# A change to a kernel

A Trainium2 kernel in Tile for eight cores. Each change is traced through the code before it is run; then its result is given, and at the end why.

## The inputs

From the reference program:

~~~python
D_MODEL = 1024
BATCH = 1
SEQ = 1024
DEPTH = 1
DEC_BATCH = 1
DEC_SEQ = 512
PAST_LEN = 128
M_HEADS = 4
M_HEAD_DIM = 256
M_WIDTH = M_HEADS * M_HEAD_DIM
M_CHUNK = 128
M_CONV = 3
A_PATTERNS = ((128, 1), (512, 4), (2048, 16))
N_GROUPS = 3
A_HEADS = 8
A_HEAD_DIM = 64
A_WIDTH = A_HEADS * A_HEAD_DIM
A_QBLOCK = 64
N_BUCKETS = 32
MAX_DISTANCE = 1024
EPS = 1e-6
N_BRANCHES = 2
IN_SPLITS = (2 * M_WIDTH, M_WIDTH, M_WIDTH, M_WIDTH, 2 * M_HEADS, 2 * M_HEADS,
             3 * N_GROUPS * A_WIDTH, A_WIDTH, N_BRANCHES * D_MODEL)
IN_COLS = sum(IN_SPLITS)
kernel_name = "hybrid_mlstm_dilated_attn_encoder"
_drawn_inputs = setup_float32
def setup_float32(seed: int = 0) -> dict:
    key = jax.random.key(0)
    ks = jax.random.split(key, 14)
    f32 = jnp.float32
    nrm = lambda k_, shape: jax.random.normal(k_, shape, f32)
    return {
        "x_prompt": nrm(ks[0], (BATCH, SEQ, D_MODEL)),
        "x_sample": nrm(ks[1], (DEC_BATCH, DEC_SEQ, D_MODEL)),
        "pre_norm_w": 1.0 + 0.1 * nrm(ks[2], (DEPTH, D_MODEL)),
        "w_in": nrm(ks[3], (DEPTH, D_MODEL, IN_COLS)) * D_MODEL ** -0.5,
        "m_conv_w": nrm(ks[4], (DEPTH, M_CONV, 2 * M_WIDTH)) * M_CONV ** -0.5,
        "m_conv_b": 0.01 * nrm(ks[5], (DEPTH, 2 * M_WIDTH)),
        "m_igate_b": 0.1 * nrm(ks[6], (DEPTH, 2, M_HEADS)),
        "m_fgate_b": jnp.linspace(3.0, 6.0, M_HEADS, dtype=f32)[None, None, :] + 0.1 * nrm(ks[7], (DEPTH, 2, M_HEADS)),
        "m_head_norm_w": 1.0 + 0.1 * nrm(ks[8], (DEPTH, M_HEADS, M_HEAD_DIM)),
        "w_proj_m": nrm(ks[9], (DEPTH, M_WIDTH, D_MODEL)) * M_WIDTH ** -0.5,
        "w_proj_a": nrm(ks[10], (DEPTH, A_WIDTH, D_MODEL)) * A_WIDTH ** -0.5,
        "w_out": nrm(ks[11], (DEPTH, D_MODEL, D_MODEL)) * D_MODEL ** -0.5,
        "post_norm_w": 1.0 + 0.1 * nrm(ks[12], (DEPTH, D_MODEL)),
        "rel_bias_table": 0.5 * nrm(ks[13], (N_BUCKETS, N_GROUPS, A_HEADS)),
    }
def setup_float32(seed=0):
    import zlib
    import numpy as np
    out = dict(_drawn_inputs(seed))
    spreads = {}
    factors = {'m_conv_b': 8.0, 'm_igate_b': 42.989}
    for name, (base, spread) in spreads.items():
        noise = np.random.default_rng([zlib.crc32(name.encode()), seed]).standard_normal(out[name].shape)
        drawn = base * np.exp(spread * noise) if base else spread * noise
        out[name] = __import__('jax').numpy.asarray(drawn.astype(out[name].dtype))
    for name, factor in factors.items():
        out[name] = (out[name] * factor).astype(out[name].dtype)
    return out
def setup_inputs():
    return {k: jnp.asarray(v).astype(jnp.bfloat16) for k, v in setup_float32(0).items()}
~~~

## The kernel

This version passes the check below. Parts that the changes do not touch are left out, as marked.

~~~python
import functools
import math
import ml_dtypes
import numpy as np
import concourse.bass as bass
from concourse import mybir
from concourse.kernels.custom_comms.operand import DstId, remote_transfer
from concourse.libnrt import PhysicalAddress, get_dma_mask_from_physical, logical_to_physical_core_id
from concourse.masks import make_identity
F32 = mybir.dt.float32
BF = mybir.dt.bfloat16
AF = mybir.ActivationFunctionType
ALU = mybir.AluOpType
AX = mybir.AxisListType
NEG = -1.0e30
EPS = 1e-6
RG = [list(range(8))]
def input_shard_spec():
    return {}
def _bucket(rel):
    nb, exact, md = 16, 8, 1024
    n = np.abs(rel)
    large = exact + (np.log(np.maximum(n, 1) / exact) / math.log(md / exact) * (nb - exact)).astype(np.int32)
    large = np.minimum(large, nb - 1)
    return (rel > 0).astype(np.int32) * nb + np.where(n < exact, n, large)
BT = [(0, -64, 1, 1), (0, 64, 1, 1), (1, 0, 1, 4), (1, -128, 1, 4), (1, 128, 1, 4), (2, 0, 2, 16), (2, 0, 4, 16)]
def _onehot():
    oh = np.zeros((33, 7 * 256), np.float32)
    for i, (g, shift, sp, dil) in enumerate(BT):
        for u in range(255):
            d = 127 - u + shift
            if d % sp == 0 and abs(d // sp) <= 64:
                oh[int(_bucket(np.array(d // sp * dil))), i * 256 + u] = 1.0
            else:
                oh[32, i * 256 + u] = NEG
    return oh
BQ_TYPES = (0, 1, 2, 4, 3, 2, 5, 6)
@functools.cache
def _pair_plan(slot):
    phys = [logical_to_physical_core_id(lg, slot, trn_type="TRN2") for lg in range(128)]
    out = {}
    for lg, ps in enumerate(phys):
        pd = phys[lg ^ 1]
        out[ps] = (pd, get_dma_mask_from_physical(ps, pd))
    return out
@functools.cache
def _gather_plan(slot):
    phys = [logical_to_physical_core_id(lg, slot, trn_type="TRN2") for lg in range(128)]
    out = {}
    for lg, ps in enumerate(phys):
        first = lg - lg % 8
        masks = [get_dma_mask_from_physical(phys[first + r], phys[first]) for r in range(8)]
        out[ps] = (lg % 8, phys[first], masks[lg % 8], sum(bin(m).count("1") for m in masks))
    return out
def sl(base, n, st):
    return slice(base, base + (n - 1) * st + 1, st)
def kernel(tc, ins, outs):
    nc = tc.nc
    pid = nc.partition_id()
    hd = pid // 2
    xp, xs_, w = ins["x_prompt"], ins["x_sample"], ins["w_in"]
# ... lines 62 to 64 left out
    with es:
        P = es.enter_context(tc.sbuf_pool(name="sb", bufs=1))
        R1 = es.enter_context(tc.sbuf_pool(name="r1", bufs=1))
        R2 = es.enter_context(tc.sbuf_pool(name="r2", bufs=1))
        R3 = es.enter_context(tc.sbuf_pool(name="r3", bufs=1))
        W2 = es.enter_context(tc.sbuf_pool(name="wk", bufs=2))
        PS = es.enter_context(tc.psum_pool(name="ps", bufs=1))
        def psum(tag, shape=(128, 512), dt=F32, bufs=None):
            return PS.tile(list(shape), dt, tag=tag, bufs=bufs, name="ps_" + tag)
        acc = lambda shape=(128, 512), dt=F32: psum("acc", shape, dt, 2)
        gen = lambda shape=(128, 512), dt=F32: psum("gen", shape, dt, 4)
        pop = lambda shape=(128, 512), dt=F32: psum("po", shape, dt, 2)
        hmp = gen
        x3 = [R2.tile([128, 4, 1024], BF, name=f"x3_{g}", offset=8192 * g) for g in range(3)]
        def loadx(g):
            src = (xp[0, 512 * g:512 * g + 512, :] if g < 2 else xs_[0, :, :]).rearrange("(b p) d -> p b d", p=128)
            for b in range(4):
                nc.sync.dma_start(out=x3[g][:, b, :], in_=src[:, b, :])
        loadx(0)
        wvm = P.tile([128, 8, 132], BF, name="wvm", tag="wvm")
        nc.sync.dma_start(out=wvm[:, :, 0:128], in_=wk[:, :, bass.ds(pid * 128 + 2048, 128)])
        wif = P.tile([128, 8, 16], BF, name="wif")
        nc.sync.dma_start(out=wif[:], in_=wk[:, :, 5120:5136])
        loadx(1)
        wqm = R3.tile([128, 8, 2, 128], BF, name="wqm", offset=12320)
# ... lines 90 to 93 left out
        wqkA = P.tile([128, 8, 6, 64], BF, name="wqkA", tag="wqkA")
# ... lines 95 to 97 left out
        wvA = P.tile([128, 8, 4, 64], BF, name="wvA", tag="wvA")
        for i, c0 in enumerate((9744, 5136 + 6 * 512, 5136 + 7 * 512, 5136 + 8 * 512)):
            nc.sync.dma_start(out=wvA[:, :, i, :], in_=wk[:, :, bass.ds(pid * 64 + c0, 64)])
        wgo = P.tile([128, 8, 4, 128], BF, name="wgo", tag="wgo")
        for i, c0 in enumerate((3072, 4096, 10256, 11280)):
            nc.sync.dma_start(out=wgo[:, :, i, :], in_=wk[:, :, bass.ds(pid * 128 + c0, 128)])
        prewb = P.tile([128, 8], BF, name="prewb")
# ... lines 105 to 118 left out
        ident = P.tile([128, 128], BF, name="ident")
        nc.scalar.dma_start(out=ident[:], in_=identd[:, :])
        cstf = P.tile([128, 3, 128], F32, name="cstf")
        nc.scalar.dma_start(out=cstf[:].rearrange("p a b -> p (a b)"), in_=cstd[:, :])
        identf = cstf[:, 2, :]
        Jm = P.tile([128, 4, 128], BF, name="Jm")
        nc.scalar.dma_start(out=Jm[:].rearrange("p a b -> p (a b)"), in_=cb3d[:, :])
        J = Jm[:, 0, :]
        mask = Jm[:, 1:3, :]
        S2 = Jm[:, 3, 0:64]
        nhalf = P.tile([128, 16], F32, name="nhalf")
        nc.gpsimd.memset(nhalf[:], -0.5)
        prew = P.tile([128, 8], F32, name="prew")
        nc.vector.tensor_copy(prew[:], prewb[:])
        qkT = P.tile([65, 6, 1536], BF, name="qkT", tag="qkT")
# ... lines 134 to 136 left out
        xT = R1.tile([128, 8, 1536], BF, name="xT", offset=0)
        ss = P.tile([128, 12], F32, name="ss")
        rst = P.tile([128, 12], F32, name="rst")
        vaug = P.tile([128, 12, 130], BF, name="vaug")
        nc.gpsimd.memset(vaug[:, :, 128:130], 1.0)
        IFt = P.tile([128, 12, 4], F32, name="IFt")
        ones1 = P.tile([1, 128], F32, name="ones1")
        onesc = P.tile([128, 1], F32, name="onesc")
        OFF = (1, 513, 1027)
        pre = R3.tile([128, 2, 1540], BF, name="pre", offset=0)
        c1 = R3.tile([128, 2, 1536], BF, name="c1", offset=6176)
        def proj(wt, g, M=128):
            ps = acc()
            for k in range(8):
                nc.tensor.matmul(ps[0:M, :], lhsT=wt(k), rhs=xT[:, k, g * 512:(g + 1) * 512], start=k == 0, stop=k == 7)
            return ps
        def xnorm(g):
            for h2 in range(2):
                ts = slice(4 * g + 2 * h2, 4 * g + 2 * h2 + 2)
                for b in (2 * h2, 2 * h2 + 1):
                    t = 4 * g + b
                    jk = W2.tile([128, 1024], BF, name="junk", tag="tf", bufs=3)
# ... lines 159 to 176 left out
        def vif(g):
            for t0, n in ((4 * g, 3), (4 * g + 3, 1)):
                ps = acc((128, 3, 132))
                for j in range(n):
                    t = t0 + j
                    for k in range(8):
                        nc.tensor.matmul(ps[:, j, :], lhsT=xT[:, k, t * 128:(t + 1) * 128], rhs=wvm[:, k, :], start=k == 0, stop=k == 7)
                nc.scalar.copy(vaug[:, t0:t0 + n, 0:128], ps[:, 0:n, 0:128])
                nc.vector.tensor_tensor(IFt[:, t0:t0 + n, :], ps[:, 0:n, 128:132], gbb[:].unsqueeze(1).to_broadcast([128, n, 4]), ALU.add)
        def qkm(g):
            for i in range(2):
                ps = proj(lambda k: wqm[:, k, i, :], g)
                nc.vector.tensor_copy(pre[:, i, OFF[g]:OFF[g] + 512], ps[:])
                nc.scalar.activation(c1[:, i, g * 512:(g + 1) * 512], ps[:], AF.Identity, scale=cw[:, i, 1:2], bias=cb[:, i:i + 1])
        xnorm(0)
        gbb = P.tile([128, 4], BF, name="gbb")
        cw = P.tile([128, 2, 3], F32, name="cw")
        cb = P.tile([128, 2], F32, name="cb")
# ... lines 195 to 199 left out
        tab = P.tile([33, 3], BF, name="tab")
        nc.vector.memset(tab[32:33, :], 1.0)
        nc.gpsimd.dma_start(out=tab[0:32, :], in_=ins["rel_bias_table"][:, :, bass.ds(pid, 1)])
        hw = P.tile([128, 1], F32, name="hw")
# ... lines 204 to 206 left out
        ohb = P.tile([33, 1792], BF, name="ohb", tag="ohb")
# ... lines 208 to 221 left out
        qkx = [P.tile([128, 2, 1536], BF, name=f"qkx{i}", tag=f"qkx{i}") for i in range(2)]
        mine, oth = qkx
        for i in (1, 0):
            for s0, n, o in ((0, 1024, 1), (1024, 512, 1027)):
                t0 = W2.tile([128, 1024], BF, name="cv0", tag="tf", bufs=3)
                t2 = W2.tile([128, 1024], BF, name="cv2", tag="tf", bufs=3)
# ... lines 228 to 243 left out
        LI = P.tile([128, 64], F32, name="LI")
        LF = P.tile([128, 64], F32, name="LF")
# ... lines 246 to 249 left out
        ab = P.tile([128, 2, 12], F32, name="ab")
# ... lines 251 to 259 left out
        Bc = P.tile([128, 64], F32, name="Bc")
        nc.vector.tensor_copy(Bc[:], psb[:, 0:64])
        A = P.tile([128, 64], F32, name="A")
# ... lines 263 to 265 left out
        Ar = P.tile([64, 128], F32, name="Ar")
        nc.vector.tensor_copy(Ar[:], psr[:])
        G = P.tile([64, 128], F32, name="G")
        nc.vector.tensor_tensor_scan(G[0:32, :], Ar[0:32, :], Ar[0:32, :], -3e38, ALU.max, ALU.max)
        nc.vector.tensor_tensor_scan(G[32:64, ::-1], Ar[32:64, ::-1], Ar[32:64, ::-1], -3e38, ALU.max, ALU.max)
        Gl = P.tile([64, 1], F32, name="Gl")
# ... lines 272 to 276 left out
        gl = P.tile([1, 2, 64], F32, name="gl")
        nc.vector.tensor_copy(gl[:], psl[0:1, :, :])
        mn = P.tile([1, 64], F32, name="mn")
        mr = P.tile([1, 2, 64], F32, name="mr")
# ... lines 281 to 292 left out
        mb = P.tile([128, 2, 64], F32, name="mb")
        nc.vector.tensor_copy(mb[:].rearrange("p a b -> p (a b)"), psm[:, 0:128])
        mc = P.tile([64, 1], F32, name="mc")
        nc.vector.tensor_copy(mc[:], psm[0:64, 128:129])
        M = P.tile([64, 128], F32, name="M")
        nc.vector.tensor_scalar(M[:], G[:], mc[:], None, ALU.max)
        NW = P.tile([128, 128], BF, name="NW")
# ... lines 300 to 303 left out
        ex = P.tile([128, 4, 64], F32, name="ex")
# ... lines 305 to 312 left out
        A16 = P.tile([128, 64], F32, name="A16")
        nc.vector.tensor_scalar(A16[:], A[:], -LN16, None, ALU.add)
        vu = P.tile([128, 12, 2, 130], BF, name="vu", tag="vu")
# ... lines 316 to 319 left out
        E = R2.tile([128, 12, 2, 128], BF, name="E", offset=9728)
        for g in range(3):
            for d in range(2):
                ps = hmp((128, 4, 128))
                for j in range(4):
                    c = 32 * d + 4 * g + j
                    nc.tensor.matmul(ps[:, j, :], lhsT=S2[:, c:c + 1].to_broadcast([128, 128]), rhs=NW[:], start=True, stop=False)
                    nc.tensor.matmul(ps[:, j, :], lhsT=ident[:], rhs=mask[:, d, :], start=False, stop=True)
                for j in range(4):
                    c = 32 * d + 4 * g + j
                    nc.scalar.activation(E[:, 4 * g + j, d, :], ps[:, j, :], AF.Exp, bias=A16[:, c:c + 1])
        for a in range(3):
            for g in range(3):
                ps = proj(lambda k: wqkA[:, k, 2 * a:2 * a + 2, :].rearrange("p a b -> p (a b)"), g)
                nc.scalar.activation(qT[0:64, a, g * 512:(g + 1) * 512], ps[0:64, :], AF.Copy, scale=0.125)
                nc.vector.tensor_copy(kT[0:64, a, g * 512:(g + 1) * 512], ps[64:128, :])
        frd = nc.dram_tensor("frd", [2048], BF)
        frow = R3.tile([1, 1792], BF, name="frow", offset=0)
        for a, b, g in ((0, 512, 0), (512, 1024, 1), (1024, 1280, 1), (1280, 1792, 2)):
            ps = gen()
            nc.tensor.matmul(ps[0:1, 0:b - a], lhsT=tab[:, g:g + 1], rhs=ohb[:, a:b], start=True, stop=True)
            nc.scalar.copy(frow[:, a:b], ps[0:1, 0:b - a])
        nc.scalar.dma_start(out=frd[0:1792].unsqueeze(0), in_=frow[:])
        Bf = P.tile([128, 7, 128], BF, name="Bf")
        nc.scalar.dma_start(out=Bf[:], in_=bass.AP(tensor=frd, offset=0, ap=[[1, 128], [256, 7], [1, 128]]))
        BQ = P.tile([128, 8, 128], BF, name="BQ", tag="BQ")
        for h4 in range(2):
            ps = gen((128, 4, 128))
            for j in range(4):
                nc.tensor.matmul(ps[:, j, :], lhsT=Bf[:, BQ_TYPES[h4 * 4 + j], :], rhs=J, start=True, stop=True)
            nc.scalar.copy(BQ[:, h4 * 4:h4 * 4 + 4, :], ps[:])
        BQf = BQ[:].rearrange("p a b -> p (a b)")
        mg = P.tile([128, 36], BF, name="mg")
        colinfo = []
        maxq = []
        def maxitem(*a):
            maxq.append((len(colinfo), *a))
            colinfo.append((a[1], a[2], a[0]))
        def domax(col, g, qb, st, kb, n, b0):
            ps = gen((128, 256))
            nc.tensor.matmul(ps[:, 0:n], lhsT=qT[0:64, g, sl(qb, 128, st)], rhs=kT[0:64, g, sl(kb, n, st)], start=True, stop=True)
            jk = W2.tile([128, 256], BF, name="mxj")
            nc.vector.tensor_tensor_reduce(jk[:, 0:n], ps[:, 0:n], BQf[:, b0:b0 + n], 1.0, -3e38, ALU.add, ALU.max, mg[:, col:col + 1])
        for s0, n in ((0, 1024), (1024, 512)):
            nb = n // 128
            for q in range(nb):
                lo, hi = (64 if q == 0 else 0), (192 if q == nb - 1 else 256)
                maxitem(0, s0 + 128 * q, 1, s0 + 128 * q - 64 + lo, hi - lo, lo)
            if n == 1024:
                for r in range(4):
                    for i in range(2):
                        maxitem(1, r + 512 * i, 4, r, 256, 256 if i == 0 else 512)
                for r in range(8):
                    maxitem(2, r, 8, r, 128, 768)
            else:
                for r in range(4):
                    maxitem(1, s0 + r, 4, s0 + r, 128, 256)
                for r in range(4):
                    maxitem(2, s0 + r, 4, s0 + r, 128, 896)
        def maxrows(rg):
            t0 = rg * 512
            prev = None
            for g in range(3):
                ps = gen()
                for c, (base, st, cg) in enumerate(colinfo):
                    if cg != g or (base >= 1024) != (rg == 2):
                        continue
                    last = base + 127 * st
                    if last < t0 or base >= t0 + 512:
                        continue
                    i0 = 0 if base >= t0 else (t0 - base + st - 1) // st
                    i1 = min(128, (t0 + 511 - base) // st + 1)
                    nc.tensor.matmul(ps[0:1, sl(base + i0 * st - t0, i1 - i0, st)], lhsT=mg[:, c:c + 1], rhs=ident[:, i0:i1], start=True, stop=True)
                cur = W2.tile([1, 512], BF, name="mrow", tag="to")
                if prev is None:
                    nc.scalar.copy(cur[:], ps[0:1, :])
                else:
                    nc.vector.tensor_tensor(cur[:], ps[0:1, :], prev[:], ALU.max)
                prev = cur
            nc.vector.tensor_scalar(qT[64:65, :, t0:t0 + 512], prev[:].unsqueeze(1).to_broadcast([1, 3, 512]), -1.0, None, ALU.mult)
        vt = []
        vidx = {}
        def addv(key, base, st, n):
            vidx[key] = len(vt)
            vt.append((key[0], base, st, n))
        for s0, n in ((0, 1024), (1024, 512)):
            for j in range(n // 128 + 1):
                lo = max(0, 128 * j - 64)
                hi = min(n, 128 * j + 64)
                addv((0, s0, j), s0 + lo, 1, hi - lo)
        for r in range(4):
# ... lines 411 to 417 left out
        NV = len(vt)
        V = R2.tile([128, NV, 128], BF, name="V", offset=0)
        nc.gpsimd.memset(V[:, :, 64:128], 2.0)
        azs = P.tile([64, 1536], BF, name="azs", tag="azs")
        v0T = R3.tile([64, 1536], BF, name="v0T", offset=6176)
        def azv(g):
            cs = slice(g * 512, (g + 1) * 512)
            ps = proj(lambda k: wvA[:, k, 0:2, :].rearrange("p a b -> p (a b)"), g)
            nc.scalar.copy(v0T[:, cs], ps[64:128, :])
            ta = W2.tile([64, 512], BF, name="ta", tag="ta")
            nc.scalar.activation(ta[:], ps[0:64, :], AF.Tanh, scale=0.5)
            nc.vector.scalar_tensor_tensor(azs[:, cs], ta[:], 1.0, ps[0:64, :], ALU.add, ALU.mult)
        g0full = [i for i in range(NV) if vt[i][0] == 0 and vt[i][3] == 128]
        g0half = [i for i in range(NV) if vt[i][0] == 0 and vt[i][3] == 64]
        def vevac(ids, rows, ps):
            j = 0
            while j < len(ids):
                e = j + 1
                while e < len(ids) and ids[e] == ids[e - 1] + 1:
                    e += 1
                nc.vector.tensor_copy(V[0:rows, ids[j]:ids[e - 1] + 1, 0:64], ps[0:rows, j:e, :])
                j = e
        def g0v():
            for ids, rows in ((g0full, 128), (g0half, 64)):
                ps = gen((128, 16, 64), BF)
                for j, i in enumerate(ids):
                    nc.tensor.transpose(ps[0:rows, j, :], v0T[:, sl(vt[i][1], rows, 1)], ident[0:64, 0:64])
                vevac(ids, rows, ps)
        rest = [i for i in range(NV) if vt[i][0] > 0]
        def vrest(a):
            ids = rest[a:a + 8]
            ps = acc((128, 8, 64))
            for j, i in enumerate(ids):
                g, base, st, n = vt[i]
                for k in range(8):
                    nc.tensor.matmul(ps[:, j, :], lhsT=xT[:, k, sl(base, n, st)], rhs=wvA[:, k, 1 + g, :], start=k == 0, stop=k == 7)
            vevac(ids, 128, ps)
        qc = lambda kk, cs: qkx[kk][:, 0, cs]
        kc = lambda kk, cs: qkx[kk][:, 1, cs]
        kt = R2.tile([128, 12, 2, 128], BF, name="kt", offset=9728 + 6144)
        for c2 in range(6):
# ... lines 459 to 464 left out
        Pm = P.tile([128, 12, 2, 128], BF, name="Pm")
        for c4 in range(3):
# ... lines 467 to 472 left out
            sc = W2.tile([128, 4, 128], BF, name="sc", tag="to")
# ... lines 474 to 476 left out
        hsum = P.tile([128, 12, 128], F32, name="hsum")
        hss = [P.tile([128, n], F32, name=f"hss{n}") for n in (8, 4)]
        written = set()
        C32, Cb = {}, {}
        def step(cpair, first, last):
            nm = W2.tile([128, 2, 130], F32, name="nm")
            for d, c in enumerate(cpair):
                col = 32 * d + c
                cs = slice(c * 128, (c + 1) * 128)
                ps = hmp((128, 2, 130))
                nc.tensor.matmul(ps[:, 0, :], lhsT=Pm[:, c, d, :], rhs=vaug[:, c, :], start=True, stop=True)
                if first:
                    nc.scalar.copy(nm[:, d, :], ps[:, 0, :])
                else:
                    for j in range(2):
                        nc.tensor.matmul(ps[:, 1, :], lhsT=qc(j, cs), rhs=Cb[d][:, j, :], start=j == 0, stop=j == 1)
                    wc = W2.tile([128, 130], F32, name="wc")
                    nc.scalar.activation(wc[:], ps[:, 1, :], AF.Copy, scale=ex[:, 3, col:col + 1])
                    nc.vector.tensor_tensor(nm[:, d, :], ps[:, 0, :], wc[:], ALU.add)
                if not last:
                    pc = hmp((128, 2, 130))
                    for j in range(2):
                        nc.tensor.matmul(pc[:, j, :], lhsT=kt[:, c, j, :], rhs=vu[:, c, d, :], start=True, stop=True)
                    cn = W2.tile([128, 2, 130], F32, name=f"C{d}")
                    cbn = W2.tile([128, 2, 130], BF, name=f"Cb{d}")
                    if first:
                        nc.vector.tensor_copy(cn[:], pc[:])
                    else:
                        nc.vector.scalar_tensor_tensor(cn[:], C32[d][:], ex[:, 1, col:col + 1], pc[:], ALU.mult, ALU.add)
                    nc.scalar.copy(cbn[:], cn[:])
                    C32[d], Cb[d] = cn, cbn
            f_, b_ = cpair
            thr = ex[:, 2, sl(f_, 2, 32 + b_ - f_)]
            rd = W2.tile([128, 2], F32, name="rd")
            nc.vector.scalar_tensor_tensor(rd[:], nm[:, :, 128], -1.0, thr, ALU.mult, ALU.max)
            nc.vector.tensor_tensor(rd[:], nm[:, :, 128], rd[:], ALU.max)
            nc.vector.reciprocal(rd[:], rd[:])
            for d, c in enumerate(cpair):
                if c not in written:
                    nc.vector.tensor_scalar(hsum[:, c, :], nm[:, d, 0:128], rd[:, d:d + 1], None, ALU.mult)
                    written.add(c)
                else:
                    nc.vector.scalar_tensor_tensor(hsum[:, c, :], nm[:, d, 0:128], rd[:, d:d + 1], hsum[:, c, :], ALU.mult, ALU.add)
                    jk = W2.tile([128, 128], BF, name="hjunk")
                    nc.scalar.activation(jk[:], hsum[:, c, :], AF.Square, accum_out=hss[c // 8][:, c % 8:c % 8 + 1])
        steps = [((c0 + s_, c0 + n - 1 - s_), s_ == 0, s_ == n - 1) for c0, n in ((0, 8), (8, 4)) for s_ in range(n)]
        GT = [P.tile([128, 8, 2, 128], BF, name="GTp"), P.tile([128, 8, 2, 64], BF, name="GTs")]
        YA = P.tile([64, 8, 192], BF, name="YA", tag="YA")
        def slotview(t, g):
            return t[:, 4 * g:4 * g + 4, 0:128] if g < 2 else t[:, :, 128:192]
        def pv_(ap, g):
            return ap.rearrange("p (a b) -> p a b", a=4 if g < 2 else 8)
        po = {}
        kq = []
        def kmajor(*a):
            kq.append((dokm, a))
        def dokm(batch, rows, bts):
            nb_ = len(batch)
            ps = gen((128, 4, 128))
            for i, (g, kb, kst, vi, qb, qs) in enumerate(batch):
                nc.tensor.matmul(ps[0:rows, i, :], lhsT=kT[0:65, g, sl(kb, rows, kst)], rhs=qT[0:65, g, sl(qb, 128, qs)], start=True, stop=False)
                bt, j0 = bts[i]
                nc.tensor.matmul(ps[0:rows, i, :], lhsT=J[:, j0:j0 + rows], rhs=Bf[:, bt, :], start=False, stop=True)
            pt = W2.tile([128, 4, 128], BF, name="pt", bufs=3)
            nc.scalar.activation(pt[0:rows, 0:nb_, :], ps[0:rows, 0:nb_, :], AF.Exp)
            for i, (g, kb, kst, vi, qb, qs) in enumerate(batch):
                for i0, i1 in ([(0, 64), (64, 128)] if qs == 8 else [(0, 128)]):
                    t = qb + i0 * qs
                    rg = t // 512
                    nc.tensor.matmul(po[rg][:, sl(t - rg * 512, i1 - i0, qs)], lhsT=V[0:rows, vi, :], rhs=pt[0:rows, i, i0:i1],
                                     start=rg in startset, stop=False, skip_group_check=True)
                    startset.discard(rg)
        startset = set()
        def openpo(rgs):
            for rg in rgs:
                po[rg] = pop()
                startset.add(rg)
        def closepo(rgs):
            for g in rgs:
                row = W2.tile([1, 512], F32, name="drow", tag="tf", bufs=3)
                nc.scalar.copy(row[:], po[g][64:65, :])
                psd = gen((128, 4))
                for q_ in range(4):
                    nc.tensor.matmul(psd[:, q_:q_ + 1], lhsT=row[:, q_ * 128:(q_ + 1) * 128], rhs=ones1[:, 0:1], start=True, stop=True)
                rdc = W2.tile([128, 4], F32, name="rdc")
                rdh = W2.tile([128, 2, 4], BF, name="rdh")
# ... lines 563 to 565 left out
                psr_ = gen()
                for q_ in range(4):
                    for h2 in range(2):
                        nc.tensor.matmul(psr_[0:64, q_ * 128:(q_ + 1) * 128], lhsT=rdh[:, h2, q_:q_ + 1].to_broadcast([128, 64]), rhs=ident[:], start=h2 == 0, stop=h2 == 1)
                azr = W2.tile([64, 512], BF, name="azr", tag="ta")
                nc.vector.tensor_tensor(azr[:], psr_[0:64, :], azs[:, g * 512:(g + 1) * 512], ALU.mult)
                nc.vector.tensor_tensor(slotview(YA, g), pv_(po[g][0:64, :], g), pv_(azr[:], g), ALU.mult)
        for s0, n in ((0, 1024), (1024, 512)):
            nb = n // 128
            rgs = [0, 1] if n == 1024 else [2]
            kq.append((openpo, (rgs,)))
            for a in range(0, nb - 1, 4):
                bl = [(0, s0 + 128 * q + 64, 1, vidx[(0, s0, q + 1)], s0 + 128 * q, 1) for q in range(a, min(a + 4, nb - 1))]
                kmajor(bl, 128, [(1, 0)] * len(bl))
            ql = nb - 1
            kmajor([(0, s0 + n - 64, 1, vidx[(0, s0, nb)], s0 + 128 * ql, 1), (0, s0, 1, vidx[(0, s0, 0)], s0, 1)], 64, [(1, 0), (0, 64)])
            for a in range(1, nb, 4):
                bl = [(0, s0 + 128 * q - 64, 1, vidx[(0, s0, q)], s0 + 128 * q, 1) for q in range(a, min(a + 4, nb))]
                kmajor(bl, 128, [(0, 0)] * len(bl))
            if n == 1024:
                for r in range(4):
                    bl, bt = [], []
                    for i in range(2):
                        for j in range(2):
                            bl.append((1, r + 512 * j, 4, vidx[(1, 0, r, j)], r + 512 * i, 4))
                            bt.append((2 + (0 if i == j else (1 if j < i else 2)), 0))
                    kmajor(bl, 128, bt)
                for r0 in (0, 4):
                    kmajor([(2, r, 8, vidx[(2, 0, r)], r, 8) for r in range(r0, r0 + 4)], 128, [(5, 0)] * 4)
            else:
                kmajor([(1, s0 + r, 4, vidx[(1, s0, r, 0)], s0 + r, 4) for r in range(4)], 128, [(2, 0)] * 4)
                kmajor([(2, s0 + r, 4, vidx[(2, s0, r)], s0 + r, 4) for r in range(4)], 128, [(6, 0)] * 4)
            kq.append((closepo, (rgs,)))
        def exch(dst, src, pat, rep):
            with tc.collective(replica_groups=RG, shared_outs=[dst], sems=1) as cc:
                (rv,) = cc.sems
                inc = cc.remote_dma_broadcast_einops(dst, src, remote_sem=rv, **{("repeat" if rep else "rearrange"): pat})
                cc.wait_inc(rv, inc, acquire=[dst])
        oz = P.tile([128, 1536], BF, name="oz", tag="ohb")
        YM = [P.tile([128, 8, 128], BF, name="YMp", tag="wvm"), P.tile([128, 8, 64], BF, name="YMs")]
        def ozu(g):
            cs = slice(g * 512, (g + 1) * 512)
            ps = proj(lambda k: wgo[:, k, 0, :], g)
            to = W2.tile([128, 512], BF, name="to")
            nc.scalar.activation(to[:], ps[:], AF.Tanh, scale=0.5)
            nc.vector.tensor_scalar(to[:], to[:], 1.0, hw[:], ALU.add, ALU.mult)
            ps = proj(lambda k: wgo[:, k, 1, :], g)
            tz = W2.tile([128, 512], BF, name="tz")
            nc.scalar.activation(tz[:], ps[:], AF.Tanh, scale=0.5)
            nc.vector.scalar_tensor_tensor(tz[:], tz[:], 1.0, ps[:], ALU.add, ALU.mult)
            nc.vector.tensor_tensor(oz[:, cs], to[:], tz[:], ALU.mult)
        YMv = lambda g: YM[0][:, 4 * g:4 * g + 4, :] if g < 2 else YM[1][:]
        def hnorm(g):
            cs = slice(g * 512, (g + 1) * 512)
            ps = gen((128, 4, 128), BF)
            for j in range(4):
                c = 4 * g + j
                hn = W2.tile([128, 128], BF, name="hn")
                nc.vector.tensor_scalar(hn[:], hsum[:, c, :], hrs[:, c:c + 1], None, ALU.mult)
                nc.tensor.transpose(ps[:, j, :], hn[:], ident[:])
            nc.vector.tensor_tensor(YMv(g), pv_(ps[:].rearrange("p a b -> p (a b)"), g), pv_(oz[:, cs], g), ALU.mult)
        fill = [lambda g=g: azv(g) for g in range(3)] + [g0v] + [lambda a=a: vrest(a) for a in range(0, len(rest), 8)]
        nfill = len(fill)
        for i, it in enumerate(maxq):
            domax(*it)
            if i % 5 == 4 and fill:
                fill.pop(0)()
            if i == 23:
                maxrows(0)
                maxrows(1)
        while fill:
            fill.pop(0)()
        maxrows(2)
        GR = [P.tile([128, 8, 2, 128], BF, name="GRp"), P.tile([128, 8, 2, 64], BF, name="GRs", tag="BQ")]
        wpa = P.tile([128, 4, 1024], BF, name="wpa", tag="wqkA")
        nc.sync.dma_start(out=wpa[:], in_=ins["w_proj_a"][0, :, :].rearrange("(r p) d -> p r d", p=128))
        wpm = R3.tile([128, 8, 1024], BF, name="wpm", offset=0)
        nc.sync.dma_start(out=wpm[:], in_=ins["w_proj_m"][0, :, :].rearrange("(r p) d -> p r d", p=128))
        fin = P.tile([128, 3, 1024], BF, name="fin", tag="vu")
        xo, xo2, pw = fin[:, 0, :], fin[0:64, 1, :], fin[:, 2, :]
        nc.sync.dma_start(out=xo, in_=xp[0, bass.ds(pid * 128, 128), :])
        nc.sync.dma_start(out=xo2, in_=xs_[0, bass.ds(pid * 64, 64), :])
        nc.sync.dma_start(out=pw, in_=ins["post_norm_w"][0, :].partition_broadcast(128))
        def gates(g):
            t = GT[0] if g < 2 else GT[1]
            for i in range(2):
                ps = proj(lambda k: wgo[:, k, 2 + i, :], g)
                dst = t[:, 4 * g:4 * g + 4, i, :] if g < 2 else t[:, :, i, :]
                nc.scalar.activation(dst, pv_(ps[:], g), AF.Tanh, scale=0.5)
        mg2 = [P.tile([128, 8, n], BF, name=f"mg2_{n}", tag="azs" if n == 128 else "ohm") for n in (128, 64)]
        def pa(pi, t0, n):
            per = 512 // n
            for j0 in range(0, 8, per):
                ps = acc((128, per, n))
                for j in range(j0, j0 + per):
                    for r in range(4):
                        nc.tensor.matmul(ps[:, j - j0, :], lhsT=wpa[:, r, j * 128:(j + 1) * 128], rhs=YAr[:, 2 * r, t0:t0 + n], start=r == 0, stop=r == 3)
                nc.vector.scalar_tensor_tensor(mg2[pi][:, j0:j0 + per, :], GR[pi][:, j0:j0 + per, 1, :], 1.0, ps[:], ALU.add, ALU.mult)
        def pm(pi, n):
            per = 512 // n
            for j0 in range(0, 8, per):
                ps = acc((128, per, n))
                for j in range(j0, j0 + per):
                    for r in range(8):
                        nc.tensor.matmul(ps[:, j - j0, :], lhsT=wpm[:, r, j * 128:(j + 1) * 128], rhs=YMr[pi][:, r, :], start=r == 0, stop=r == 7)
                tm = W2.tile([128, per, n], BF, name="tm", tag="tz")
                nc.vector.scalar_tensor_tensor(tm[:], GR[pi][:, j0:j0 + per, 0, :], 1.0, ps[:], ALU.add, ALU.mult)
                nc.vector.tensor_tensor(mg2[pi][:, j0:j0 + per, :], mg2[pi][:, j0:j0 + per, :], tm[:], ALU.add)
        def wout(pi, n, xr, yt):
            pss = []
            fs = W2.tile([128, 2], F32, name="fs")
            for hf in range(2):
                ps = pop()
                for j in range(8):
                    nc.tensor.matmul(ps[0:n, :], lhsT=mg2[pi][:, j, :], rhs=wo[:, j, hf * 512:(hf + 1) * 512], start=j == 0, stop=j == 7)
                jk = W2.tile([128, 512], BF, name="fjunk", tag="ta")
                nc.scalar.activation(jk[0:n, :], ps[0:n, :], AF.Square, accum_out=fs[0:n, hf:hf + 1])
                pss.append(ps)
            rs = W2.tile([128, 1], F32, name="frs")
            nc.vector.tensor_tensor(rs[0:n, :], fs[0:n, 0:1], fs[0:n, 1:2], ALU.add)
            nc.vector.tensor_scalar(rs[0:n, :], rs[0:n, :], 1.0 / 1024, 4 * EPS, ALU.mult, ALU.add)
            nc.gpsimd.tensor_tensor(rs[0:n, :], rs[0:n, :], nhalf[0:n, 0:1], ALU.pow)
            t0_ = W2.tile([128, 512], BF, name="tf0", tag="to")
            t1_ = W2.tile([128, 512], BF, name="tf1", tag="to")
            nc.scalar.activation(t0_[0:n, :], pss[0][0:n, :], AF.Copy, scale=rs[0:n, :])
            nc.vector.scalar_tensor_tensor(t1_[0:n, :], pss[1][0:n, :], rs[0:n, :], pw[0:n, 512:1024], ALU.mult, ALU.mult)
            nc.vector.tensor_tensor(yt[:, 512:1024], t1_[0:n, :], xr[:, 512:1024], ALU.add)
            nc.vector.tensor_tensor(t0_[0:n, :], t0_[0:n, :], pw[0:n, 0:512], ALU.mult)
            nc.vector.tensor_tensor(yt[:, 0:512], t0_[0:n, :], xr[:, 0:512], ALU.add)
        yo = P.tile([128, 1024], BF, name="yo", tag="qkx1")
        yo2 = P.tile([64, 1024], BF, name="yo2", tag="qkx0")
        ya = R2.tile([128, 8, 1024], BF, name="ya", offset=6144)
        ya2 = P.tile([128, 4, 1024], BF, name="ya2", tag="wgo")
        def gather0(dst, src, slot):
            same = _gather_plan(0) == _gather_plan(1)
            with tc.collective(replica_groups=RG, shared_outs=[dst], sems=2) as cc:
                passed = cc.remote_sem_update_broadcast(cc.sems[1]).ins
                for arm in tc.SwitchCoreId([mybir.EngineType.Pool], n=128 if same else 512):
                    rank, pd, em, tot = _gather_plan(arm.node_id_4 & 1)[arm.pa.phys]
                    pa_ = PhysicalAddress.from_phys(pd)
                    cc.remote_dma_fused([remote_transfer(dst_ids=[DstId(rid=pa_.rid, pnc=pa_.pnc)], dma_engine_mask=em,
                                                         remote_sem=cc.sems[0].sem, src=src, dst=slot(dst, rank))])
                    if rank == 0:
                        cc.wait_inc(cc.sems[0], tot, acquire=[dst])
                cc.wait_inc(cc.sems[1], passed.remote_sem_inc(), acquire=[dst])
        hsa = [P.tile([128, 8, n], F32, name=f"hsa{n}") for n in (8, 4)]
        hrs = P.tile([128, 12], F32, name="hrs")
        YAr = P.tile([128, 8, 192], BF, name="YAr")
        YMr = [P.tile([128, 8, n], BF, name=f"YMr{n}", tag=f"YMr{n}") for n in (128, 64)]
        gx = lambda pi: exch(GR[pi][:].rearrange("p s a b -> p s (a b)"), GT[pi][:].rearrange("p s a b -> p s (a b)"), "R p S f -> S p R f", False)
        ymx = lambda pi: exch(YMr[pi][:], YM[pi][:], "R p S f -> S p R f", False)
        def hsx(pi):
            cs = slice(0, 8) if pi == 0 else slice(8, 12)
            exch(hsa[pi][:], hss[pi][:], "R p f -> S p R f", True)
            nc.vector.tensor_reduce(hrs[:, cs], hsa[pi][:, bass.ds(hd * 2, 2), :].rearrange("p a c -> p c a"), AX.X, ALU.add)
            nc.gpsimd.tensor_scalar(hrs[:, cs], hrs[:, cs], 16.0 / 256, 16 * EPS, ALU.mult, ALU.add)
            nc.gpsimd.tensor_tensor(hrs[:, cs], hrs[:, cs], nhalf[:, 0:8 if pi == 0 else 4], ALU.pow)
        def yax():
            exch(YAr[0:64, :, :], YA[:], "R p S f -> S p R f", False)
            nc.vector.tensor_copy(YAr[64:128, 0:8:2, :], YAr[0:64, 1:8:2, :])
        def loadwo():
            nc.sync.dma_start(out=wo[:], in_=ins["w_out"][0, :, :].rearrange("(r p) d -> p r d", p=128))
        def store(q_, eng, dst, src):
            for arm in tc.SwitchCoreId([eng], n=128 if _gather_plan(0) == _gather_plan(1) else 512):
                if arm.logical % 8 == 0:
                    q_.dma_start(out=dst, in_=src)
        wo = R1.tile([128, 8, 1024], BF, name="wo", offset=0)
        after = {0: [lambda: ozu(0), lambda: gates(0)], 1: [lambda: ozu(1), lambda: gates(1)], 2: [lambda: gx(0), lambda: ozu(2)],
                 3: [lambda: gates(2), loadwo, lambda: gx(1)], 7: [lambda: hsx(0)], 8: [yax]}
        ki = 0
        for i in range(12):
            step(*steps[i])
            k1_ = min(len(kq), max(0, (i - 1)) * len(kq) // 7)
            for f_, a_ in kq[ki:k1_]:
                f_(*a_)
            ki = k1_
            for f_ in after.get(i, ()):
                f_()
        hsx(1)
        pa(0, 0, 128)
        hnorm(0)
        hnorm(1)
        ymx(0)
        pa(1, 128, 64)
        hnorm(2)
        ymx(1)
        pm(0, 128)
        wout(0, 128, xo, yo)
        pm(1, 64)
        gather0(ya[:], yo[:], lambda t, r_: t[:, r_, :])
        store(nc.sync, mybir.EngineType.SP, outs[0][0, :, :].rearrange("(r p) f -> p r f", p=128), ya[:])
        wout(1, 64, xo2, yo2)
        gather0(ya2[:], yo2[:], lambda t, r_: t[64 * (r_ // 4):64 * (r_ // 4) + 64, r_ % 4, :])
        for h2 in range(2):
            store(nc.sync, mybir.EngineType.SP, outs[1][0, 256 * h2:256 * h2 + 256, :].rearrange("(r p) f -> p r f", p=64), ya2[64 * h2:64 * h2 + 64, :, :])
~~~

## The check

Each version is built for the chip and then run in the instruction-level simulator with its race detector on. The run must end, and the outputs must be finite and agree with the reference within bounds. A version can fail by a data race, a semaphore race, a deadlock, NaN or inf, wrong values, a read of memory that it has not written, or a refusal by the build. The simulator fills memory that was never written with NaN and refuses most reads of bytes that still belong to an earlier tile. Tile gives a tile its slot at its first write; tiles of one tag take their slots in the order in which the code first writes them, while other ready work may be reordered; a deadlock over slots is found when the kernel is built.

## Change 1, to the kernel above

~~~diff
--- before.py
+++ after.py
@@ -521,9 +521,8 @@
                     nc.scalar.activation(jk[:], hsum[:, c, :], AF.Square, accum_out=hss[c // 8][:, c % 8:c % 8 + 1])
         steps = [((c0 + s_, c0 + n - 1 - s_), s_ == 0, s_ == n - 1) for c0, n in ((0, 8), (8, 4)) for s_ in range(n)]
         GT = [P.tile([128, 8, 2, 128], BF, name="GTp"), P.tile([128, 8, 2, 64], BF, name="GTs")]
-        YA = P.tile([64, 8, 192], BF, name="YA", tag="YA")
-        def slotview(t, g):
-            return t[:, 4 * g:4 * g + 4, 0:128] if g < 2 else t[:, :, 128:192]
+        YA = [P.tile([64, 8, 128], BF, name="YAp"), P.tile([64, 8, 64], BF, name="YAs")]
+        YAv = lambda g: YA[0][:, 4 * g:4 * g + 4, :] if g < 2 else YA[1][:]
         def pv_(ap, g):
             return ap.rearrange("p (a b) -> p a b", a=4 if g < 2 else 8)
         po = {}
@@ -569,7 +568,7 @@
                         nc.tensor.matmul(psr_[0:64, q_ * 128:(q_ + 1) * 128], lhsT=rdh[:, h2, q_:q_ + 1].to_broadcast([128, 64]), rhs=ident[:], start=h2 == 0, stop=h2 == 1)
                 azr = W2.tile([64, 512], BF, name="azr", tag="ta")
                 nc.vector.tensor_tensor(azr[:], psr_[0:64, :], azs[:, g * 512:(g + 1) * 512], ALU.mult)
-                nc.vector.tensor_tensor(slotview(YA, g), pv_(po[g][0:64, :], g), pv_(azr[:], g), ALU.mult)
+                nc.vector.tensor_tensor(YAv(g), pv_(po[g][0:64, :], g), pv_(azr[:], g), ALU.mult)
         for s0, n in ((0, 1024), (1024, 512)):
             nb = n // 128
             rgs = [0, 1] if n == 1024 else [2]
@@ -624,28 +623,9 @@
                 nc.vector.tensor_scalar(hn[:], hsum[:, c, :], hrs[:, c:c + 1], None, ALU.mult)
                 nc.tensor.transpose(ps[:, j, :], hn[:], ident[:])
             nc.vector.tensor_tensor(YMv(g), pv_(ps[:].rearrange("p a b -> p (a b)"), g), pv_(oz[:, cs], g), ALU.mult)
-        fill = [lambda g=g: azv(g) for g in range(3)] + [g0v] + [lambda a=a: vrest(a) for a in range(0, len(rest), 8)]
-        nfill = len(fill)
-        for i, it in enumerate(maxq):
-            domax(*it)
-            if i % 5 == 4 and fill:
-                fill.pop(0)()
-            if i == 23:
-                maxrows(0)
-                maxrows(1)
-        while fill:
-            fill.pop(0)()
-        maxrows(2)
         GR = [P.tile([128, 8, 2, 128], BF, name="GRp"), P.tile([128, 8, 2, 64], BF, name="GRs", tag="BQ")]
         wpa = P.tile([128, 4, 1024], BF, name="wpa", tag="wqkA")
         nc.sync.dma_start(out=wpa[:], in_=ins["w_proj_a"][0, :, :].rearrange("(r p) d -> p r d", p=128))
-        wpm = R3.tile([128, 8, 1024], BF, name="wpm", offset=0)
-        nc.sync.dma_start(out=wpm[:], in_=ins["w_proj_m"][0, :, :].rearrange("(r p) d -> p r d", p=128))
-        fin = P.tile([128, 3, 1024], BF, name="fin", tag="vu")
-        xo, xo2, pw = fin[:, 0, :], fin[0:64, 1, :], fin[:, 2, :]
-        nc.sync.dma_start(out=xo, in_=xp[0, bass.ds(pid * 128, 128), :])
-        nc.sync.dma_start(out=xo2, in_=xs_[0, bass.ds(pid * 64, 64), :])
-        nc.sync.dma_start(out=pw, in_=ins["post_norm_w"][0, :].partition_broadcast(128))
         def gates(g):
             t = GT[0] if g < 2 else GT[1]
             for i in range(2):
@@ -653,31 +633,30 @@
                 dst = t[:, 4 * g:4 * g + 4, i, :] if g < 2 else t[:, :, i, :]
                 nc.scalar.activation(dst, pv_(ps[:], g), AF.Tanh, scale=0.5)
         mg2 = [P.tile([128, 8, n], BF, name=f"mg2_{n}", tag="azs" if n == 128 else "ohm") for n in (128, 64)]
-        def pa(pi, t0, n):
+        def part(pi, n, i, acc_):
+            w_, nr, src, st = ((wpm, 8, YMr, 1), (wpa, 4, YAr, 2))[i]
             per = 512 // n
             for j0 in range(0, 8, per):
                 ps = acc((128, per, n))
                 for j in range(j0, j0 + per):
-                    for r in range(4):
-                        nc.tensor.matmul(ps[:, j - j0, :], lhsT=wpa[:, r, j * 128:(j + 1) * 128], rhs=YAr[:, 2 * r, t0:t0 + n], start=r == 0, stop=r == 3)
-                nc.vector.scalar_tensor_tensor(mg2[pi][:, j0:j0 + per, :], GR[pi][:, j0:j0 + per, 1, :], 1.0, ps[:], ALU.add, ALU.mult)
-        def pm(pi, n):
-            per = 512 // n
-            for j0 in range(0, 8, per):
-                ps = acc((128, per, n))
-                for j in range(j0, j0 + per):
-                    for r in range(8):
-                        nc.tensor.matmul(ps[:, j - j0, :], lhsT=wpm[:, r, j * 128:(j + 1) * 128], rhs=YMr[pi][:, r, :], start=r == 0, stop=r == 7)
-                tm = W2.tile([128, per, n], BF, name="tm", tag="tz")
-                nc.vector.scalar_tensor_tensor(tm[:], GR[pi][:, j0:j0 + per, 0, :], 1.0, ps[:], ALU.add, ALU.mult)
-                nc.vector.tensor_tensor(mg2[pi][:, j0:j0 + per, :], mg2[pi][:, j0:j0 + per, :], tm[:], ALU.add)
+                    for r in range(nr):
+                        nc.tensor.matmul(ps[:, j - j0, :], lhsT=w_[:, r, j * 128:(j + 1) * 128], rhs=src[pi][:, st * r, :], start=r == 0, stop=r == nr - 1)
+                g_, m_ = GR[pi][:, j0:j0 + per, i, :], mg2[pi][:, j0:j0 + per, :]
+                if not acc_:
+                    nc.vector.scalar_tensor_tensor(m_, g_, 1.0, ps[:], ALU.add, ALU.mult)
+                else:
+                    tm = W2.tile([128, per, n], BF, name="tm", tag="tz")
+                    nc.vector.scalar_tensor_tensor(tm[:], g_, 1.0, ps[:], ALU.add, ALU.mult)
+                    nc.vector.tensor_tensor(m_, m_, tm[:], ALU.add)
+        pm = lambda pi, n: part(pi, n, 0, False)
+        pa = lambda pi, n: part(pi, n, 1, True)
         def wout(pi, n, xr, yt):
             pss = []
             fs = W2.tile([128, 2], F32, name="fs")
             for hf in range(2):
                 ps = pop()
                 for j in range(8):
-                    nc.tensor.matmul(ps[0:n, :], lhsT=mg2[pi][:, j, :], rhs=wo[:, j, hf * 512:(hf + 1) * 512], start=j == 0, stop=j == 7)
+                    nc.tensor.matmul(ps[0:n, :], lhsT=mg2[pi][:, j, :], rhs=wo_[0][:, j, hf * 512:(hf + 1) * 512], start=j == 0, stop=j == 7)
                 jk = W2.tile([128, 512], BF, name="fjunk", tag="ta")
                 nc.scalar.activation(jk[0:n, :], ps[0:n, :], AF.Square, accum_out=fs[0:n, hf:hf + 1])
                 pss.append(ps)
@@ -710,7 +689,7 @@
                 cc.wait_inc(cc.sems[1], passed.remote_sem_inc(), acquire=[dst])
         hsa = [P.tile([128, 8, n], F32, name=f"hsa{n}") for n in (8, 4)]
         hrs = P.tile([128, 12], F32, name="hrs")
-        YAr = P.tile([128, 8, 192], BF, name="YAr")
+        YAr = [P.tile([128, 8, n], BF, name=f"YAr{n}") for n in (128, 64)]
         YMr = [P.tile([128, 8, n], BF, name=f"YMr{n}", tag=f"YMr{n}") for n in (128, 64)]
         gx = lambda pi: exch(GR[pi][:].rearrange("p s a b -> p s (a b)"), GT[pi][:].rearrange("p s a b -> p s (a b)"), "R p S f -> S p R f", False)
         ymx = lambda pi: exch(YMr[pi][:], YM[pi][:], "R p S f -> S p R f", False)
@@ -720,38 +699,54 @@
             nc.vector.tensor_reduce(hrs[:, cs], hsa[pi][:, bass.ds(hd * 2, 2), :].rearrange("p a c -> p c a"), AX.X, ALU.add)
             nc.gpsimd.tensor_scalar(hrs[:, cs], hrs[:, cs], 16.0 / 256, 16 * EPS, ALU.mult, ALU.add)
             nc.gpsimd.tensor_tensor(hrs[:, cs], hrs[:, cs], nhalf[:, 0:8 if pi == 0 else 4], ALU.pow)
-        def yax():
-            exch(YAr[0:64, :, :], YA[:], "R p S f -> S p R f", False)
-            nc.vector.tensor_copy(YAr[64:128, 0:8:2, :], YAr[0:64, 1:8:2, :])
+        def yax(pi):
+            exch(YAr[pi][0:64, :, :], YA[pi][:], "R p S f -> S p R f", False)
+            nc.vector.tensor_copy(YAr[pi][64:128, 0:8:2, :], YAr[pi][0:64, 1:8:2, :])
+        wo_ = []
         def loadwo():
+            wo_.append(R1.tile([128, 8, 1024], BF, name="wo", offset=0))
+            wo = wo_[0]
             nc.sync.dma_start(out=wo[:], in_=ins["w_out"][0, :, :].rearrange("(r p) d -> p r d", p=128))
         def store(q_, eng, dst, src):
             for arm in tc.SwitchCoreId([eng], n=128 if _gather_plan(0) == _gather_plan(1) else 512):
                 if arm.logical % 8 == 0:
                     q_.dma_start(out=dst, in_=src)
-        wo = R1.tile([128, 8, 1024], BF, name="wo", offset=0)
-        after = {0: [lambda: ozu(0), lambda: gates(0)], 1: [lambda: ozu(1), lambda: gates(1)], 2: [lambda: gx(0), lambda: ozu(2)],
-                 3: [lambda: gates(2), loadwo, lambda: gx(1)], 7: [lambda: hsx(0)], 8: [yax]}
-        ki = 0
+        fill = [lambda g=g: azv(g) for g in range(3)] + [g0v] + [lambda a=a: vrest(a) for a in range(0, len(rest), 8)]
         for i in range(12):
             step(*steps[i])
-            k1_ = min(len(kq), max(0, (i - 1)) * len(kq) // 7)
-            for f_, a_ in kq[ki:k1_]:
-                f_(*a_)
-            ki = k1_
-            for f_ in after.get(i, ()):
-                f_()
+            for it in maxq[3 * i:3 * i + 3]:
+                domax(*it)
+            if fill and i < 11:
+                fill.pop(0)()
+            if i == 7:
+                hsx(0)
+                maxrows(0)
+                maxrows(1)
+        while fill:
+            fill.pop(0)()
         hsx(1)
-        pa(0, 0, 128)
-        hnorm(0)
-        hnorm(1)
-        ymx(0)
-        pa(1, 128, 64)
-        hnorm(2)
-        ymx(1)
-        pm(0, 128)
+        maxrows(2)
+        wpm = R3.tile([128, 8, 1024], BF, name="wpm", offset=0)
+        nc.sync.dma_start(out=wpm[:], in_=ins["w_proj_m"][0, :, :].rearrange("(r p) d -> p r d", p=128))
+        fin = P.tile([128, 3, 1024], BF, name="fin", tag="vu")
+        xo, xo2, pw = fin[:, 0, :], fin[0:64, 1, :], fin[:, 2, :]
+        nc.sync.dma_start(out=xo, in_=xp[0, bass.ds(pid * 128, 128), :])
+        nc.sync.dma_start(out=xo2, in_=xs_[0, bass.ds(pid * 64, 64), :])
+        nc.sync.dma_start(out=pw, in_=ins["post_norm_w"][0, :].partition_broadcast(128))
+        ozu(0)
+        ozu(1)
+        nprompt = [i for i, e in enumerate(kq) if e[0] is closepo][0] + 1
+        mid = {2: [lambda: hnorm(0), lambda: hnorm(1), lambda: ymx(0)], 4: [lambda: gates(0)], 6: [lambda: gates(1), lambda: gx(0)], 8: [lambda: ozu(2)],
+               nprompt - 1: [lambda: hnorm(2), lambda: yax(0), lambda: ymx(1)],
+               nprompt + 1: [lambda: gates(2), lambda: gx(1), loadwo], nprompt + 3: [lambda: pm(0, 128)], len(kq) - 1: [lambda: yax(1)]}
+        for i, (f_, a_) in enumerate(kq):
+            f_(*a_)
+            for h_ in mid.get(i, ()):
+                h_()
+        pa(0, 128)
+        pm(1, 64)
         wout(0, 128, xo, yo)
-        pm(1, 64)
+        pa(1, 64)
         gather0(ya[:], yo[:], lambda t, r_: t[:, r_, :])
         store(nc.sync, mybir.EngineType.SP, outs[0][0, :, :].rearrange("(r p) f -> p r f", p=128), ya[:])
         wout(1, 64, xo2, yo2)
~~~

### Trace

1. Hunks in order.
 - `YA` [64, 8, 192], tag "YA", becomes `YAp` [64, 8, 128] and `YAs` [64, 8, 64]. `slotview` becomes `YAv`, and `closepo` writes through it.
 - The max/fill loop, and the loads of `wpm` (R3, offset 0) and `fin` (tag "vu"), move later.
 - `pa` and `pm` merge into `part`; `pm` now writes `mg2` and `pa` adds to it.
 - `YAr` splits in two, and `yax` takes a `pi`.
 - `wo` (R1, offset 0) is created inside `loadwo` and read as `wo_[0]`.
 - The 12 steps run first with `domax` and fills between them. Attention follows, with a `mid` table of hooks.

2. Split of `YA`. In `closepo`, g=0 writes `YA[0][:, 0:4, :]`, g=1 writes `YA[0][:, 4:8, :]` and g=2 writes `YA[1][:]`. `pv_` gives [64, 4, 128] twice, then [64, 8, 64], so the shapes match. Bytes per partition are 3072 before and 2048 + 1024 after. `YAr` goes from 8·192·2 = 3072 to 2048 + 1024. A further user of tag "YA" in the left-out lines cannot be excluded; if there is one, growth is at most 3 KiB. No total can be formed.

3. Does every partition of `YAr[pi]` that `part` reads get written? `exch(YAr[pi][0:64, :, :], ...)` fills slots 0..7 on partitions 0..63. The copy fills partitions 64..127 of slots 0, 2, 4, 6 from slots 1, 3, 5, 7. `part` with `st` = 2 reads `src[pi][:, 2r, :]` for r = 0..3, so only even slots. All 128 partitions are covered, and the read widths of 128 and 64 equal the tiles' widths.

4. `domax` schedule. `maxq` holds 8 + 4·2 + 8 = 24 prompt items and 4 + 4 + 4 = 12 sample items, 36 in all. Step 0 runs items 0..2, step 7 runs 21..23, step 11 runs 33..35. `maxrows(0)` and `maxrows(1)` come after step 7 and take only columns with base below 1024, which are 0..23. All of those are in `mg` by then. `maxrows(2)` comes after step 11 and reads 24..35. No unwritten `mg` column is read.

5. Fills. The list is 3 `azv`, `g0v` and 24/8 = 3 `vrest`, 7 in all. They are popped at steps 0..6; the final `while` finds nothing. `g0v` follows all three `azv`, so `v0T` is complete. `wpm` at R3 0..16384 overlaps `v0T` at 6176, and its load is issued after the fills, so the last `v0T` reader comes earlier in the code.

6. `hsx(0)` after step 7. Pairs are (s, 7−s). At s = 4 the pair (4, 3) finds both chunks in `written`, and by s = 7 all eight columns of `hss[0]` carry an `accum_out`. `hsx(1)` follows step 11, when the sample pairs have filled `hss[1]`. Both precede every `hnorm`.

7. `kq` length. The prompt gives openpo 1, kmajor 2 + 1 + 2 + 4 + 2 = 11, closepo 1: 13 entries, indices 0..12, so `nprompt` = 13. The sample gives 1 + 5 + 1 = 7, indices 13..19. The `mid` keys are 2, 4, 6, 8, 12, 14, 16, 19: all distinct, so no hook overwrites another, and all below 20, so each runs.

8. Hook order against data.
 - Index 2: `hnorm(0)` and `hnorm(1)` read `oz` columns 0..1023, written by `ozu(0)` and `ozu(1)` just before the loop; `ymx(0)` follows.
 - Index 6: `gates(1)`, then `gx(0)`; `gates(0)` was at 4.
 - Index 8: `ozu(2)`; `hnorm(2)` is at 12.
 - Index 12: after `closepo([0, 1])`, `yax(0)` sends a finished `YA[0]`.
 - Index 14: `gates(2)`, `gx(1)`, `loadwo`.
 - Index 19: after `closepo([2])`, `yax(1)`.
 Each consumer follows its producer in the code, from which the dependencies are built.

9. `wo` over `xT`. `xT` spans R1 0..24576 and `wo` 0..16384. The last `xT` readers are `ozu(2)` at 8 and `gates(2)` at 14, both ahead of `loadwo`. `wo_[0]` exists before `wout`. The names `wpm`, `GR`, `YAr` and `YMr` are all bound before index 16 calls `part`. Does `ya` at R2 6144 hurt `V`, which holds 38 tiles of 256 bytes up to 9728? It is first written by `gather0`, after every `dokm`.

10. Tag "azs" has one buffer, and `mg2[0]` shares it. `pm(0, 128)` at index 16 makes the first write of `mg2[0]`, while `closepo([2])` at index 19 still reads `azs[:, g * 512:(g + 1) * 512]` with g = 2. So a slot is asked for before the last reader of its old tile appears in the code. Is that a cycle? The write waits for the release of `azs`, which waits for `closepo([2])`. Does `closepo([2])` need anything that `pm(0)` holds? `pm(0)` has per = 4, so j0 = 0 and 4 fill both "acc" slots and stop there; its non-accumulating branch takes no `tm`. Entries 17, 18 and 19 use "gen", `pt`, `po[2]`, `drow` on "tf", `rdc`, `rdh` and `azr` on "ta". None is "acc" or "azs", and none reads `mg2`.

11. Step 10 continued: could the blocked Vector write sit ahead of `closepo`'s Vector work in the queue? VectorE is strict FIFO, so that would hang if it were emitted first. First writes within one tag keep code order; `azr` and the `YA` write belong to other tags and may be scheduled while the `mg2` write is held for a slot. The next "acc" user after `pm(0)` is `pa(0)`, outside this chain. No cycle closes by the printed lines, though a part of `closepo` (`rdc`, `rdh`) is left out.

12. Other shared tags. `fin` on "vu" now follows all `step` reads of `vu`. `GRs` on "BQ" is filled by `gx(1)`, after the last `domax`. `mg2[1]` on "ohm" is first written by `pm(1, 64)` after the loop; other users of "ohm", if there are any, are in left-out lines. "to" carries `sc`, then `mrow`, then `ozu`'s `to`, then `tf0`/`tf1`. In `maxrows`, `prev` and `cur` need two slots, and there are two.

13. PSUM and operands. "gen" has 4 slots; one step's two directions take `ps` and `pc` each, 4 in total, released by copies that need only W2 tiles. `maxrows` holds one at a time. "po" serves regions 0 and 1, then 2, then `wout`. `startset` logic is untouched, so the first matmul of each region still starts its bank. In `part`, `ps` is 512 fp32, one bank; each j group starts and ends before the next, so a later start clears bits only of finished groups, consistent with the Trainium skill's PSUM page. Each Vector op takes one PSUM input, within that page's limit.

14. Arithmetic. `pm` stores (GR0 + 1)·M into `mg2`, and `pa` adds (GR1 + 1)·A through `tm`. This is the same sum in the other order. `wout(0)` follows `pa(0)`, and `wout(1)` follows `pa(1)`. Collectives run in one order on every core.

15. Weighing. No fault follows for certain. The riskiest new access is the early `mg2[0]` write on "azs". It closes because `closepo([2])` uses no slot that `pm(0)` holds. If it did not close, the result would be a slot deadlock at the build. A lesser risk is space, if "YA" had a hidden sharer. The forecast is that the version passes.

Verdict before the run: it passes the check (chance of passing: 70 in 100).

### Result

The version passed the check.

## Why change 1 passed

A near version deadlocked:

~~~text
concourse.bass_interp.DeadlockException: Deadlock detected!
Tile wo_1154 (needed by I-2467, InstDMACopy from kernel.py::713) is waiting for a slot of tag 'offset=0 bytes=16384 bufs=1 align_bytes=32' of pool 'r1' (bufs=1); live tiles on the bytes of that tag's free slots: xT_172.
Tile fin_1137 (needed by I-1138, InstDMACopy from kernel.py::633) is waiting for a slot of tag 'vu' of pool 'sb' (bufs=1); all of that tag's slots are held by vu_811.
Tile v0T_1043 (needed by I-1203, InstTensorCopy from kernel.py::426) is waiting for a slot of tag 'offset=6176 bytes=3072 bufs=1 align_bytes=32' of pool 'r3' (bufs=1); live tiles on the bytes of that tag's free slots: wpm_1135.
[cut]
~~~

From that version to this one (the hunks that bear on the fault; 3 others are left out):

~~~diff
--- before.py
+++ after.py
@@ -627,11 +627,4 @@
         wpa = P.tile([128, 4, 1024], BF, name="wpa", tag="wqkA")
         nc.sync.dma_start(out=wpa[:], in_=ins["w_proj_a"][0, :, :].rearrange("(r p) d -> p r d", p=128))
-        wpm = R3.tile([128, 8, 1024], BF, name="wpm", offset=0)
-        nc.sync.dma_start(out=wpm[:], in_=ins["w_proj_m"][0, :, :].rearrange("(r p) d -> p r d", p=128))
-        fin = P.tile([128, 3, 1024], BF, name="fin", tag="vu")
-        xo, xo2, pw = fin[:, 0, :], fin[0:64, 1, :], fin[:, 2, :]
-        nc.sync.dma_start(out=xo, in_=xp[0, bass.ds(pid * 128, 128), :])
-        nc.sync.dma_start(out=xo2, in_=xs_[0, bass.ds(pid * 64, 64), :])
-        nc.sync.dma_start(out=pw, in_=ins["post_norm_w"][0, :].partition_broadcast(128))
         def gates(g):
             t = GT[0] if g < 2 else GT[1]
@@ -732,4 +727,11 @@
         hsx(1)
         maxrows(2)
+        wpm = R3.tile([128, 8, 1024], BF, name="wpm", offset=0)
+        nc.sync.dma_start(out=wpm[:], in_=ins["w_proj_m"][0, :, :].rearrange("(r p) d -> p r d", p=128))
+        fin = P.tile([128, 3, 1024], BF, name="fin", tag="vu")
+        xo, xo2, pw = fin[:, 0, :], fin[0:64, 1, :], fin[:, 2, :]
+        nc.sync.dma_start(out=xo, in_=xp[0, bass.ds(pid * 128, 128), :])
+        nc.sync.dma_start(out=xo2, in_=xs_[0, bass.ds(pid * 64, 64), :])
+        nc.sync.dma_start(out=pw, in_=ins["post_norm_w"][0, :].partition_broadcast(128))
         ozu(0)
         ozu(1)
~~~

The order most easily broken is `wpm` against `v0T`: both lie in pool `R3`, `wpm` at bytes 0 to 16384 and `v0T` at 6176 to 9248. Here the fills, with `azv` and `g0v`, run inside the 12-step loop, and `while fill:` ends before `wpm = R3.tile(...)` and its load. So `v0T` takes its bytes first and is read out by `g0v` before `wpm` needs them.

The near version kept the `wpm` load ahead of that loop. The message shows the result: `v0T_1043` waits on bytes held by `wpm_1135`. By the code, `wpm` is free only after `pm`, which writes `mg2[0]` in tag "azs"; that slot is freed by `closepo`, which needs `V`, whose group-0 tiles come from `v0T`. The ring closes. The message is cut, so this ring is likely rather than printed.

`fin_1137` behind `vu_811` and `wo_1154` behind `xT_172` are probably consequences: later `step` calls need "gen" slots behind `g0v`, and `xT` readers stall. Whether the early `fin` alone deadlocks is not run.

The deciding rule is stated by the check: a tile gets its slot at its first write. The original kernel was protected by its own fills, popped in its `domax` loop before the same load.

On a chip. No chip run of this version is shown, and a pass in the simulator leaves that open.

The trace in hindsight. Step 5 decided it: seven fills, popped at steps 0 to 6, then the `wpm` load over the `v0T` bytes. Step 12 placed `fin` after every `vu` read; the original kernel loads `fin` ahead of the steps that read `vu` and passes, so no run shows that this move was needed. Steps 10 and 11 and the ranking in step 15 treated "azs" as the riskiest place; the near run's message names the R3 bytes among the blocked slots, with "azs" likely only one link of that ring. The pass settles the doubts on "azs", on the space for a split `YA`, and on sharers of "ohm". Steps 2, 11 and 12 rested partly on left-out lines.

To carry over. When work is moved past a load whose tile lies on fixed offsets or a shared tag, check that every earlier tile on those bytes is first written, in code order, before that load and that its last read, which may come later in the code, does not wait for the new tile, and follow what the new tile's release waits for.
